# A change to a kernel

A Trainium2 kernel in raw Bass for eight cores. Each change is traced through the code before it is run; then its result is given, and at the end why.

## The inputs

From the reference program:

~~~python
D_MODEL = 1024
BATCH = 4
SEQ = 4096
DEPTH = 1
DEC_BATCH = 16
DEC_SEQ = 16
PAST_LEN = 4096
CHUNK = 64
D_MIX = D_MODEL
D_POOL = D_MIX // 2
D_CONV = D_MIX - D_POOL
POOL_WINDOWS = (2, 4, 8, 16)
N_POOL_GROUPS = len(POOL_WINDOWS)
POOL_GROUP = D_POOL // N_POOL_GROUPS
POOL_HIST = max(POOL_WINDOWS) - 1
CONV_WIDTH = 31
CONV_HIST = CONV_WIDTH - 1
D_IN = 2 * D_POOL + 3 * D_CONV
RMS_EPS = 1e-6
LN_EPS = 1e-5
kernel_name = "hymba_pool_conformer_stream"
def setup_inputs(seed: int = 0) -> dict:
    key = jax.random.key(seed)
    ks = jax.random.split(key, 16)
    f32 = jnp.float32
    nrm = lambda k, s: jax.random.normal(k, s, f32)
    return {
        'x_prompt': nrm(ks[0], (BATCH, SEQ, D_MODEL)),
        'x_sample': nrm(ks[1], (DEC_BATCH, DEC_SEQ, D_MODEL)),
        'cache_pool': nrm(ks[2], (DEPTH, DEC_BATCH, POOL_HIST, D_POOL)),
        'cache_conv': 0.5 * nrm(ks[3], (DEPTH, DEC_BATCH, CONV_HIST, D_CONV)),
        'norm_g': 1.0 + 0.05 * nrm(ks[4], (DEPTH, D_MODEL)),
        'w_in': nrm(ks[5], (DEPTH, D_MODEL, D_IN)) * D_MODEL ** -0.5,
        'pool_mix': nrm(ks[6], (DEPTH, N_POOL_GROUPS, POOL_GROUP, POOL_GROUP)) * POOL_GROUP ** -0.5,
        'pool_scale': 1.0 + 0.1 * nrm(ks[7], (DEPTH, D_POOL)),
        'dw_w': nrm(ks[8], (DEPTH, CONV_WIDTH, D_CONV)) * CONV_WIDTH ** -0.5,
        'dw_b': 0.02 * nrm(ks[9], (DEPTH, D_CONV)),
        'ln_g': 1.0 + 0.05 * nrm(ks[10], (DEPTH, D_CONV)),
        'ln_b': 0.02 * nrm(ks[11], (DEPTH, D_CONV)),
        'pw_w': nrm(ks[12], (DEPTH, D_CONV, D_CONV)) * D_CONV ** -0.5,
        'pw_b': 0.02 * nrm(ks[13], (DEPTH, D_CONV)),
        'w_out': nrm(ks[14], (DEPTH, D_MIX, D_MODEL)) * D_MIX ** -0.5,
        'final_g': 1.0 + 0.05 * nrm(ks[15], (D_MODEL,)),
    }
~~~

## The kernel

This version passes the check below. Parts that the changes do not touch are left out, as marked.

~~~python
import functools
from contextlib import ExitStack
import numpy as np
import concourse.bass as bass
import concourse.mybir as mybir
from concourse.bass_utils import run_bass_kernel_spmd
F32 = mybir.dt.float32
BF16 = mybir.dt.bfloat16
ALU = mybir.AluOpType
AF = mybir.ActivationFunctionType
class Sched:
    def __init__(self, nc):
# ... lines 13 to 20 left out
    def op(self, eng, fn, reads=(), writes=(), dma=None, batch=None):
# ... lines 22 to 38 left out
        if dma is not None and dma in self.last_dma and not same_batch:
            deps.add(self.last_dma[dma])
        deps.discard(idx)
        self.ops.append(dict(eng=eng, fn=fn, deps=deps, dma=dma, batch=batch))
# ... lines 43 to 53 left out
    def emit(self, stack):
# ... lines 55 to 59 left out
        cnt = {}
# ... lines 61 to 67 left out
        for i, o in enumerate(ops):
# ... lines 69 to 80 left out
            for sd, d in need.items():
                key = (o['eng'], sd)
                if waited.get(key, 0) < pos[d]:
                    waited[key] = pos[d]
                    w.append(d)
# ... lines 86 to 98 left out
        for st in cnt:
            nm = ('d_' + st[1]) if isinstance(st, tuple) else ('e_' + st)
            sems[st] = stack.enter_context(nc.semaphore(nm))
        nwait = 0
        for i, o in enumerate(ops):
            e = engs[o['eng']]
# ... lines 105 to 120 left out
NPH = 16
NQ = 4
TAU = 128
VT = 130
UT = 129
WINS = (2, 4, 8, 16)
NTAP = 31
NG = 64
GCH = 8
NCHUNK = 8
# ... lines 131 to 136 stand in the diff
        return nc.dram_tensor(name, list(shape), F32, kind="ExternalInput").ap()
    def dout(name, shape):
        return nc.dram_tensor(name, list(shape), F32, kind="ExternalOutput").ap()
    xp_d = din("xp", (2048, 1024))
    xh_d = din("xh", (64, 1024))
    cpool_d = din("cpool", (30, 512))
    cconv_d = din("cconv", (60, 512))
    win_d = din("w_in", (128, 20, 8, 128))
    wout_d = din("w_out", (128, 8, 1024))
    pww_d = din("pw_w", (128, 4, 512))
    pmw_d = din("pool_mix", (128, 4, 128))
    fg_d = din("final_g", (1, 1024))
    ng_d = din("norm_g", (1, 1024))
    rows_d = din("rows", (3, 512))
    wt_d = din("wtab", (128, NCHUNK, 384))
    pp_d = din("pp", (128, NPP))
# ... lines 153 to 155 left out
    sp_pool_d = dout("sp_pool", (15, 512))
    sp_conv_d = dout("sp_conv", (30, 512))
    ss_pool_d = dout("ss_pool", (30, 512))
    ss_conv_d = dout("ss_conv", (60, 512))
# ... lines 160 to 162 left out
    with ExitStack() as st:
        def at(off, name, shape, dt):
            n = 1
            for s_ in shape[1:]:
                n *= s_
            n *= 2 if dt == BF16 else 4
            off = (off + 31) // 32 * 32
            assert base + off + n <= top, (name, base + off + n, top)
            return nc.alloc_sbuf_tensor_at(name, list(shape), dt, offset=base + off), off + n
        o = 0
        HT, o = at(o, "HT", (128, NQ, 8, 512), BF16)
        z_win = o
        WIN, o = at(o, "WIN", (128, 20, 1024), BF16)
        WOUT, z = at(z_win, "WOUT", (128, 8, 1024), BF16)
        PWW, z = at(z, "PWW", (128, 4, 512), BF16)
# ... lines 178 to 185 left out
        z_u = o
        U, o = at(o, "U", (128, 4, NPH, UT), F32)
        CO, z = at(z_u, "CO", (128, NPH, 512), F32)
        assert z <= o
        z_a = o
        XA = []
        for k in range(4):
# ... lines 193 to 204 stand in the diff
        z_p = z
        PA, z = at(z, "PA", (128, NPH, UT), F32)
        PB, z = at(z, "PB", (128, NPH, UT), F32)
        o = max(o, z)
        SGC = [None, None]
        SGC[0], z = at(z_p, "SGC0", (128, 4, 512), F32)
        SGC[1], z = at(z, "SGC1", (128, 4, 512), F32)
        assert z <= o
        z_v = o
        VST = [None, None]
# ... lines 215 to 227 left out
        LT = [None, None, None]
        LT[0], z = at(z, "LT0", (128, 512), F32)
        LT[1], z = at(z, "LT1", (128, 512), F32)
        LT[2], z = at(z, "LT2", (128, 512), F32)
        assert z <= o
        z_w = o
        WT = [None, None, None]
# ... lines 235 to 242 stand in the diff
            XR[k], z = at(z, "XR%d" % k, (128, 1024), F32)
        LNO, z = at(z, "LNO", (128, 4, 512), BF16)
        o = max(o, z)
        GB, o = at(o, "GB", (128, 1024), F32)
        LNG, z = at(o - 4096, "LNG", (128, 512), F32)
        LNB, z = at(z, "LNB", (128, 512), F32)
        z_f = o
        STA, o = at(o, "STA", (64, 512), F32)
        STB, o = at(o, "STB", (64, 512), F32)
        FGB, z = at(z_f, "FGB", (128, 1024), F32)
        ID32, o = at(o, "ID32", (128, 128), F32)
        IDB, o = at(o, "IDB", (128, 128), BF16)
        PP, o = at(o, "PP", (128, NPP), F32)
        o = (o + 31) // 32 * 32
        NEGH, o = at(o, "NEGH", (128, 4), F32)
        STAT, o = at(o, "STAT", (128, 72), F32)
        BNS, o = at(o, "BNS", (128, 17, 6), F32)
        MV, o = at(o, "MV", (128, 17, 2), F32)
        RLN, o = at(o, "RLN", (128, 17), F32)
        o = (o + 31) // 32 * 32
        IOT, o = at(o, "IOT", (128, 16), F32)
        CNT, o = at(o, "CNT", (128, 16), F32)
        INV, o = at(o, "INV", (128, 4, 16), F32)
        T16, o = at(o, "T16", (128, 16), F32)
# ... lines 267 to 300 stand in the diff
            i = cnt['ps'] % 8
            cnt['ps'] += 1
            return i, 'PS%d' % i
        def r3(ap, a):
            return ap.rearrange("p (a b) -> p a b", a=a)
        def load(dst, src, key, chan, eng='sp', extra=()):
            S.op(eng, lambda e: e.dma_start(out=dst, in_=src), writes=[key] + list(extra), dma=chan)
        def act(out, in_, func, reads, writes, **kw):
            S.op('act', lambda e: e.activation(out=out, in_=in_, func=func, **kw), reads=reads, writes=writes)
        def tt(out, a, b, op, reads, writes, eng='dve'):
            S.op(eng, lambda e: e.tensor_tensor(out=out, in0=a, in1=b, op=op), reads=reads, writes=writes)
        def ts(out, a, s1, op0, reads, writes, s2=None, op1=None, eng='dve'):
            if op1 is None:
                S.op(eng, lambda e: e.tensor_scalar(out=out, in0=a, scalar1=s1, scalar2=None, op0=op0),
                     reads=reads, writes=writes)
            else:
                S.op(eng, lambda e: e.tensor_scalar(out=out, in0=a, scalar1=s1, scalar2=s2, op0=op0, op1=op1),
                     reads=reads, writes=writes)
        def stt(out, a, s, b, op0, op1, reads, writes):
            S.op('dve', lambda e: e.scalar_tensor_tensor(out=out, in0=a, scalar=s, in1=b, op0=op0, op1=op1),
                 reads=reads, writes=writes)
        def mm(out, lhsT, rhs, start, stop, reads, writes):
            S.op('pe', lambda e: e.matmul(out, lhsT=lhsT, rhs=rhs, start=start, stop=stop),
                 reads=reads, writes=writes)
        def tr(out, in_, ident, reads, writes):
            S.op('pe', lambda e: e.transpose(out=out, in_=in_, identity=ident), reads=reads, writes=writes)
        MU, MVB, MVA, MGP, MGC = 8, 0, 4, 12, 16
        wkey = {}
        def load_win(lo, hi, chan):
            for m in range(lo, hi):
                wkey[m] = 'WIN%d' % lo
            S.op('pool', lambda e: e.dma_start(out=WIN[:, lo:hi, :],
                                               in_=win_d[:, lo:hi].rearrange("p m k c -> p m (k c)")),
                 writes=['WIN%d' % lo], dma=chan)
        def wk(m, k):
# ... lines 336 to 343 stand in the diff
            return STAT[:, c:c + 1], 'ST%d' % c
        def rms(i, xt, xk, a, npart, junk, junkk):
            ss, ssk = stat(i, a)
            rs, rsk = stat(i, a + 1)
            S.op('act', lambda e: e.activation(out=junk, in_=xt, func=AF.Square, scale=1.0 / 32.0,
                                               accum_out=ss[0:npart, :]),
                 reads=[xk, 'STAT'], writes=[ssk, junkk])
            ts(ss[0:npart, :], ss[0:npart, :], EPS_RMS, ALU.add, [ssk], [ssk])
            tt(rs[0:npart, :], ss[0:npart, :], NEGH[0:npart, 0:1], ALU.pow, [ssk, 'NEGH', 'STAT'], [rsk], eng='pool')
            return rs, rsk
# ... lines 354 to 364 stand in the diff
            n = 64 if p == 'h' else 128
            h = hg_of[p]
            b, bk = psum()
            for k in range(8):
                tr(PSH[b][:, k * n:(k + 1) * n], HG[h][0:n, k * 128:(k + 1) * 128], IDB[0:n, 0:n],
                   ['HG%d' % h, 'IDB'], [bk])
            if p == 'h':
                act(HTH[:], r3(PSH[b][:, 0:512], 8), AF.Copy, [bk], ['HTH'])
            else:
                q, pq = p // 4, p % 4
                act(HT[:, q, :, pq * 128:(pq + 1) * 128], r3(PSH[b], 8), AF.Copy, [bk], ['HT%d' % p])
        def proj(q, m):
            b, bk = psum()
            if q == 'h':
                n = 64 if m < 12 else 32
                for k in range(8):
                    mm(PSB_[b][:, 0:n], wk(m, k), HTH[:, k, 0:n], k == 0, k == 7, [wkey[m], 'HTH'], [bk])
            else:
                hk = ['HT%d' % (4 * q + j) for j in range(4)]
                for k in range(8):
                    mm(PSB_[b][:], wk(m, k), HT[:, q, k, :], k == 0, k == 7, [wkey[m]] + hk, [bk])
            return PSB_[b], bk
        def u_unit(q, c):
            acc, bk = proj(q, MU + c)
            if q == 'h':
                act(US[:, c, :, 16:32], r3(acc[:, 0:32], 2), AF.Copy, [bk], ['USn%d' % c])
                act(U[:, c, :, 0:1], acc[:, 32:64].rearrange("p (a b) -> p a b", b=2)[:, :, 1:2], AF.Copy,
# ... lines 392 to 397 stand in the diff
                act(THH[:, c, :], acc[:, 0:64], AF.Tanh, [bk], ['THH%d' % c], scale=0.5)
                acc2, bk2 = proj(q, MVA + c)
                stt(VS32[:, c, :, 32:48], r3(THH[:, c, 0:32], 2), 1.0, r3(acc2[:, 0:32], 2), ALU.add, ALU.mult,
                    [bk2, 'THH%d' % c], ['VSn%d' % c])
                stt(VH[:, c, :, :], THH[:, c, 32:64].rearrange("p (a b) -> p a b", b=2), 1.0,
                    acc2[:, 32:64].rearrange("p (a b) -> p a b", b=2), ALU.add, ALU.mult,
                    [bk2, 'THH%d' % c], ['VH%d' % c])
                return
            t = cnt['th'] % 2
            cnt['th'] += 1
            act(TH[t][:], acc[:], AF.Tanh, [bk], ['TH%d' % t], scale=0.5)
            acc2, bk2 = proj(q, MVA + c)
            s = q % 2
            th3, ac3 = r3(TH[t][:], 4), r3(acc2[:], 4)
            stt(VST[s][:, c, :, 2:VT], th3, 1.0, ac3, ALU.add, ALU.mult, [bk2, 'TH%d' % t], ['VST%dc%d' % (s, c)])
            v32 = V32T[:, c, :].rearrange("p (t a) -> p a t", t=2)[:, 4 * q:4 * q + 4, :]
            stt(v32, th3[:, :, 126:128], 1.0, ac3[:, :, 126:128], ALU.add, ALU.mult,
                [bk2, 'TH%d' % t], ['V32T%d_%d' % (q, c)])
        def v_halo(q):
            s = q % 2
            S.op('pool', lambda e: e.tensor_copy(out=VST[s][:, :, :, 0:2], in_=VH[:, :, 4 * q:4 * q + 4, :]),
                 reads=['VH%d' % c for c in range(4)], writes=['VST%dh' % s])
        def v_shuffle(q):
            s = q % 2
            S.op('sp', lambda e: e.dma_start(
                out=vd_d[q].rearrange("(c p) x -> p c x", p=128), in_=VST[s][:].rearrange("p c a x -> p c (a x)")),
                reads=['VST%dc%d' % (s, c) for c in range(4)] + ['VST%dh' % s], writes=['VD%d' % q], dma='vw%d' % s)
            S.op('sp', lambda e: e.dma_start(
                out=VS[32 * q:32 * q + 32, :, :],
                in_=vd_d[q].rearrange("(g j) (a x) -> (j a) g x", j=8, a=4)),
                reads=['VD%d' % q], writes=['VS%d' % q], dma='vr%d' % s)
        def add(out, a, b, rd, wr):
            tt(out, a, b, ALU.add, rd, wr)
        def pool_init():
            for t, k in ((PA, 'PA'), (PB, 'PB')):
                S.op('dve', lambda e, t=t: e.memset(t[:, :, 0:1], 0.0), writes=[k])
        def pool_group(c):
            uk = ['U%dq%d' % (c, q) for q in range(4)] + ['U%dh' % c]
            u3 = U[:, c]
# ... lines 437 to 440 left out
            def level(dst, dk, src, sk, k):
                add(dst[:, k:16, :], src[:, k:16, :], src[:, 0:16 - k, :], sk, [dk])
                add(dst[:, 0:k, 1:UT], src[:, 0:k, 1:UT], src[:, 16 - k:16, 0:TAU], sk, [dk])
            def last(src, sk):
                stt(PL[:, c, :, :], src[:, :, 1:UT], 1.0 / WINS[c], u3[:, :, 1:UT], ALU.mult, ALU.subtract,
                    sk + uk, ['PL%d' % c])
                tt(T16[:], src[:, :, 1:2].rearrange("p a b -> p (a b)"), INV[:, c, :], ALU.mult,
                   sk + ['INV%d' % c], ['T16'])
                tt(PL[:, c, :, 0:1].rearrange("p a b -> p (a b)"), T16[:],
                   u3[:, :, 1:2].rearrange("p a b -> p (a b)"), ALU.subtract, ['T16'] + uk, ['PL%d' % c])
            n = 0
            while k < WINS[c]:
                dst, dk = bufs[n % 2]
                n += 1
                items.append(functools.partial(level, dst, dk, src, sk, k))
                src, sk = dst, [dk]
                k *= 2
            items.append(functools.partial(last, src, sk))
            return items
        def pool_sample():
            for m, w in enumerate(WINS):
# ... lines 462 to 464 left out
                bufs = [(PSA, 'PSA'), (PSB, 'PSB')]
# ... lines 466 to 476 left out
                stt(r3(PLS[:, m, :], 2), src[:, :, 16:32], 1.0 / w, us[:, :, 16:32], ALU.mult, ALU.subtract,
                    sk + uk, ['PLS%d' % m])
        def gp_unit(q, c):
            acc, bk = proj(q, MGP + c)
            b, pk = psum()
            if q == 'h':
                act(SGPH[:, c, :], acc[:, 0:32], AF.Silu, [bk], ['SGPH%d' % c])
                mm(PSB_[b][:, 0:32], PMW[:, c, :], PLS[:, c, :], True, True, ['PMW', 'PLS%d' % c], [pk])
                stt(MIXPH[:, c, :], PSB_[b][:, 0:32], PP[:, c:c + 1], SGPH[:, c, :], ALU.mult, ALU.mult,
                    [pk, 'PP', 'SGPH%d' % c], ['MIXPH%d' % c])
                return
            s = cnt['sgp'] % 3
            cnt['sgp'] += 1
            act(SGP[s][:], acc[:], AF.Silu, [bk], ['SGP%d' % s])
            plq = PL[:, c, 4 * q:4 * q + 4, :].rearrange("p a b -> p (a b)")
            mm(PSB_[b][:], PMW[:, c, :], plq, True, True, ['PMW', 'PL%d' % c], [pk])
            stt(plq, PSB_[b][:], PP[:, c:c + 1], SGP[s][:], ALU.mult, ALU.mult,
                [pk, 'PP', 'SGP%d' % s], ['MIXP%d_%d' % (q, c)])
# ... lines 495 to 512 stand in the diff
            for hf in range(2):
                b, bk = psum()
                for gl in range(4):
                    g = ch * 8 + hf * 4 + gl
                    for bb in range(3):
                        mm(PSB_[b][:, gl * 128:(gl + 1) * 128], VS[:, g, 2 - bb:2 - bb + 128],
                           WT[s][:, (hf * 4 + gl) * 3 + bb, :], bb == 0, bb == 2,
                           vsk + ['WT%d_%d' % (s, j) for j in range(8)], [bk])
                c0 = (ch * 8 + hf * 4) * 8
                tt(CO[:, :, c0:c0 + 32].rearrange("p t (g j) -> p t g j", j=8),
                   PSB_[b][:].rearrange("p (g t j) -> p t g j", g=4, j=8),
                   DWB[:, c0:c0 + 32].rearrange("p (g j) -> p g j", j=8).unsqueeze(1).to_broadcast([128, 16, 4, 8]),
                   ALU.add, [bk, 'DWB'], ['CO%d_%d' % (ch, hf)])
        cok = ['CO%d_%d' % (ch, hf) for ch in range(8) for hf in range(2)]
        def conv_sample():
            for c in range(4):
                dw = PP[:, 21 + 31 * c:21 + 31 * c + 31]
                for s in range(2):
                    row = VS32[:, c, s, 2:33]
                    win = bass.AP(row.tensor, row.offset, [list(row.ap[0]), [1, 16], [1, NTAP]])
                    tt(PRODS[:, s], win, dw.unsqueeze(1).to_broadcast([128, 16, NTAP]), ALU.mult,
                       ['VSn%d' % c, 'VSh%d' % c, 'PP'], ['PRS'])
                S.op('dve', lambda e, c=c: e.tensor_reduce(
                    out=COS[:, c, :], in_=PRODS[:].rearrange("p s t k -> p (s t) k"),
                    axis=mybir.AxisListType.X, op=ALU.add),
                    reads=['PRS'], writes=['CS%d' % c])
                ts(COS[:, c, :], COS[:, c, :], 0.5, ALU.mult, ['CS%d' % c, 'PP'], ['CS%d' % c],
                   s2=PP[:, 4 + c:5 + c], op1=ALU.add)
        def ln_stats(q):
            for p in range(4 * q, 4 * q + 4):
                S.op('dve', lambda e, p=p: e.bn_stats(out=BNS[:, p, :], in_=CO[:, p, :]),
                     reads=cok, writes=['BNS%d' % p])
            for p in range(4 * q, 4 * q + 4):
                S.op('dve', lambda e, p=p: e.bn_aggr(out=MV[:, p, :], in_=BNS[:, p, :]),
                     reads=['BNS%d' % p], writes=['MV%d' % q])
            ln_rs(MV[:, 4 * q:4 * q + 4, 1:2].rearrange("p a b -> p (a b)"), RLN[:, 4 * q:4 * q + 4], 'MV%d' % q,
                  'RLN%d' % q, 128, 4)
        def ln_rs(var, rs, mk, rk, n, w):
            ts(rs, var, EPS_LN, ALU.add, [mk], [rk])
            tt(rs, rs, NEGH[0:n, 0:w], ALU.pow, [rk, 'NEGH'], [rk], eng='pool')
        def ln_apply_p(q, pq):
            p = 4 * q + pq
            ln_tile(CO[:, p, :], MV[:, p, 0:1], RLN[:, p:p + 1], 128, LNO[:, pq, :], 'LNO%d' % pq,
                    cok + ['MV%d' % q], 'RLN%d' % q)
        def ln_apply(q):
            for pq in range(4):
                ln_apply_p(q, pq)
        def ln_h():
            b, bk = psum()
            for c in range(4):
                tr(PSB_[b][0:32, c * 128:(c + 1) * 128], COS[:, c, :], ID32[:], ['CS%d' % c, 'ID32'], [bk])
            S.op('dve', lambda e: e.bn_stats(out=BNS[0:32, 16, :], in_=PSB_[b][0:32, :]), reads=[bk], writes=['BNS16'])
            S.op('dve', lambda e: e.bn_aggr(out=MV[0:32, 16, :], in_=BNS[0:32, 16, :]), reads=['BNS16'],
                 writes=['MVh'])
            ln_rs(MV[0:32, 16, 1:2], RLN[0:32, 16:17], 'MVh', 'RLNh', 32, 1)
            ln_tile(PSB_[b][0:32, :], MV[0:32, 16, 0:1], RLN[0:32, 16:17], 32, LNOH[:], 'LNOH', [bk, 'MVh'], 'RLNh')
        def lno_trans_h():
            b, bk = psum()
            for c in range(4):
                tr(PSH[b][:, c * 32:(c + 1) * 32], LNOH[:, c * 128:(c + 1) * 128], IDB[0:32, 0:32],
                   ['LNOH', 'IDB'], [bk])
            act(LNOTH[:].rearrange("p a b -> p (a b)"), PSH[b][:, 0:128], AF.Copy, [bk], ['THLNO'])
# ... lines 575 to 581 left out
        def lno_trans(q):
            for cc in range(2):
                b, bk = psum()
                for c in range(2):
                    for pq in range(4):
                        tr(PSH[b][:, c * 512 + pq * 128:c * 512 + pq * 128 + 128],
                           LNO[:, pq, (cc * 2 + c) * 128:(cc * 2 + c + 1) * 128], IDB[:],
                           ['LNO%d' % pq, 'IDB'], [bk])
                act(LNOT[:, cc * 2:cc * 2 + 2, :].rearrange("p a b -> p (a b)"), PSH[b], AF.Copy, [bk],
                    ['LNOT%d' % cc])
        def pw(q):
            s = q if q == 'h' else q % 2
            n = 32 if q == 'h' else 512
            src = LNOTH if q == 'h' else LNOT
            for m in range(4):
                b, bk = psum()
                for c in range(4):
                    mm(PSB_[b][:, 0:n], PWW[:, c, m * 128:(m + 1) * 128], src[:, c, 0:n], c == 0, c == 3,
                       ['PWW', 'THLNO' if q == 'h' else 'LNOT%d' % (c // 2)], [bk])
                dst = MIXCH[:, m, :] if q == 'h' else MIXC[s][:, m, :]
                sg = SGCH[:, m, :] if q == 'h' else SGC[s][:, m, :]
                stt(dst, PSB_[b][:, 0:n], PP[:, 8 + m:9 + m], sg, ALU.add, ALU.mult,
                    [bk, 'PP', ('SGCH_%d' % m if q == 'h' else 'SGC%s_%d' % (s, m))], [('MIXCH_%d' % m if q == 'h' else 'MIXC%s_%d' % (s, m))] )
        def gc_unit(q, m):
            acc, bk = proj(q, MGC + m)
            if q == 'h':
                act(SGCH[:, m, :], acc[:, 0:32], AF.Silu, [bk], ['SGCH_%d' % m])
            else:
                act(SGC[q % 2][:, m, :], acc[:], AF.Silu, [bk], ['SGC%d_%d' % (q % 2, m)])
        def load_xr(p):
            s = p % 4
            load(XR[s][:], xt_d[p], 'XR%d' % s, 'xr%d' % s, 'sp')
        def out_mm(p, nh):
            b, bk = psum()
            n = 32 if p == 'h' else 128
            for e_ in range(8):
# ... lines 618 to 620 left out
                else:
                    q, pq = p // 4, p % 4
# ... lines 623 to 627 left out
            xr, xk = (XH[0:32, :], 'XH') if p == 'h' else (XR[p % 4][:], 'XR%d' % (p % 4))
            tt(xr[:, nh * 512:(nh + 1) * 512], PSB_[b][0:n, :], xr[:, nh * 512:(nh + 1) * 512], ALU.add,
               [bk, xk], [xk])
        def fin(p):
            n = 32 if p == 'h' else 128
            i = 16 if p == 'h' else p
            xr, xk = (XH[0:32, :], 'XH') if p == 'h' else (XR[p % 4][:], 'XR%d' % (p % 4))
            return rms(i, xr, xk, 2, n, JUNKB[0:n, :], 'JUNKB')
        def fin2(p, rs, rsk):
            n = 32 if p == 'h' else 128
            xr, xk = (XH[0:32, :], 'XH') if p == 'h' else (XR[p % 4][:], 'XR%d' % (p % 4))
            stt(xr, xr, rs[0:n, :], FGB[0:n, :], ALU.mult, ALU.mult, [xk, rsk, 'FGB'], [xk])
            if p == 'h':
                S.op('sp', lambda e: e.dma_start(out=ys_d, in_=xr), reads=[xk], writes=['o_ys'], dma='st_s')
            else:
                S.op('sp', lambda e: e.dma_start(
                    out=yp_d.rearrange("(t p) d -> p t d", p=NPH)[p], in_=xr),
                    reads=[xk], writes=['o_yp%d' % p], dma='st%d' % (p % 4))
        def state_rows(src, nrows, scale, dst, stg, stgk, reads, okey, chan):
            b, bk = psum()
            for c in range(4):
                tr(PSB_[b][0:nrows, c * 128:(c + 1) * 128], src(c), ID32[:], reads(c) + ['ID32'], [bk])
            act(stg[0:nrows, :], PSB_[b][0:nrows, :], AF.Copy, [bk], [stgk], scale=scale)
            S.op('sp', lambda e: e.dma_start(out=dst, in_=stg[0:nrows, :]), reads=[stgk], writes=[okey], dma=chan)
        def state_out(kind):
            if kind == 'ss_pool':
# ... lines 654 to 657 left out
            elif kind == 'ss_conv':
# ... lines 659 to 662 left out
            elif kind == 'sp_pool':
                state_rows(lambda c: U[:, c, 1:16, TAU:UT].rearrange("p a b -> p (a b)"), 15, 1.0, sp_pool_d,
                           STA, 'STA', lambda c: ['U%dq%d' % (c, q) for q in range(4)], 'o_spp', 'st_a')
            else:
                state_rows(lambda c: V32T[:, c, 2:32], 30, 0.5, sp_conv_d, STB, 'STB',
                           lambda c: ['V32T%d_%d' % (q, c) for q in range(4)], 'o_spc', 'st_b')
        def cache_prep():
            for m in range(4):
                b, bk = psum()
                tr(PSB_[b][:, 0:30], STA[0:30, m * 128:(m + 1) * 128], ID32[0:30, 0:30], ['STA', 'ID32'], [bk])
                act(US[:, m, :, 1:16], r3(PSB_[b][:, 0:30], 2), AF.Copy, [bk], ['USh%d' % m])
            for c in range(4):
                b, bk = psum()
                tr(PSB_[b][:, 0:60], STB[0:60, c * 128:(c + 1) * 128], ID32[0:60, 0:60], ['STB', 'ID32'], [bk])
# ... lines 677 to 779 stand in the diff
            for _ in range(n):
# ... lines 781 to 864 stand in the diff
        info = S.emit(st)
        info['sbuf'] = base + o_end
        info['top'] = top
    return nc, info
_CACHE = {}
def _get_program():
# ... lines 871 to 873 left out
def _pack_pp(inp, pos0):
# ... lines 875 to 884 left out
    pp[:, 21:145] = dw.T.reshape(4, 128, NTAP).transpose(1, 0, 2).reshape(128, 4 * NTAP)
    return pp
def _wtab(dw):
    w = np.zeros((512, 96), np.float32)
    w[:, 32:32 + NTAP] = np.asarray(dw, np.float32).T
# ... lines 890 to 894 left out
    p = np.arange(NPH)
    k = 30 + s[:, None, None] - p[None, None, :] - 16 * b[None, :, None]
    ch = 8 * g[None, :] + j[:, None]
    t = w[ch[:, :, None, None], 32 + k[:, None, :, :]]
    return np.ascontiguousarray(t.reshape(128, NCHUNK, 384))
def kernel(**inputs):
# ... lines 901 to 938 left out
    sp_pool = np.empty((1, 4, 15, 512), np.float32)
    sp_conv = np.empty((1, 4, 30, 512), np.float32)
    ss_pool = np.empty((1, 16, 15, 512), np.float32)
    ss_conv = np.empty((1, 16, 30, 512), np.float32)
# ... lines 943 to 952 left out
~~~

## The check

Each version is built for the chip and then run in the instruction-level simulator with its race detector on. The run must end, and the outputs must be finite and agree with the reference within bounds. A version can fail by a data race, a semaphore race, a deadlock, NaN or inf, wrong values, a read of memory that it has not written, or a refusal by the build. The simulator fills memory that was never written with NaN and refuses most reads of bytes that still belong to an earlier tile.

## Change 1, to the kernel above

~~~diff
--- before.py
+++ after.py
@@ -131,6 +131,8 @@
 EPS_RMS = 1e-6
 EPS_LN = 1e-5
 NPP = 145
+NHG = 4
+NXA = 8
 def build_program():
     nc = bass.Bass("TRN2", target_bir_lowering=False)
     def din(name, shape):
@@ -193,12 +195,10 @@
             t, o = at(o, "XA%d" % k, (128, 1024), F32)
             XA.append(t)
         HG = []
-        for k in range(3):
+        for k in range(NHG):
             t, o = at(o, "HG%d" % k, (128, 1024), BF16)
             HG.append(t)
-        JUNKA, o = at(o, "JUNKA", (128, 1024), BF16)
         THH, o = at(o, "THH", (128, 4, 64), F32)
-        PRODS, o = at(o, "PRODS", (128, 2, 16, NTAP), F32)
         PSA, o = at(o, "PSA", (128, 2, 32), F32)
         PSB, o = at(o, "PSB", (128, 2, 32), F32)
         PL, z = at(z_a, "PL", (128, 4, NPH, TAU), BF16)
@@ -235,8 +235,12 @@
         for k in range(3):
             WT[k], o = at(o, "WT%d" % k, (128, 24, 128), BF16)
         WTAB = [None, None]
-        WTAB[0], o = at(o, "WTAB0", (128, 24, 16), BF16)
-        WTAB[1], o = at(o, "WTAB1", (128, 24, 16), BF16)
+        WTAB[0], o = at(o, "WTAB0", (128, 24, 16), F32)
+        WTAB[1], o = at(o, "WTAB1", (128, 24, 16), F32)
+        z = z_w
+        for k in range(4, NXA):
+            t, z = at(z, "XA%d" % k, (128, 1024), F32)
+            XA.append(t)
         XR = [None] * 4
         z = z_w
         for k in range(4):
@@ -267,34 +271,40 @@
         V32T, o = at(o, "V32T", (128, 4, 32), F32)
         VH, o = at(o, "VH", (128, 4, 16, 2), BF16)
         XH, o = at(o, "XH", (64, 1024), F32)
+        ONE, o = at(o, "ONE", (1, 128), F32)
         HTH, o = at(o, "HTH", (128, 8, 64), BF16)
         US, o = at(o, "US", (128, 4, 2, 32), F32)
         VS32, o = at(o, "VS32", (128, 4, 2, 48), F32)
         PLS, o = at(o, "PLS", (128, 4, 32), BF16)
         PMW, o = at(o, "PMW", (128, 4, 128), BF16)
-        SGPH, o = at(o, "SGPH", (128, 4, 32), F32)
-        SGCH, o = at(o, "SGCH", (128, 4, 32), F32)
-        COS, o = at(o, "COS", (128, 4, 32), F32)
-        MIXPH, o = at(o, "MIXPH", (128, 4, 32), BF16)
-        MIXCH, o = at(o, "MIXCH", (128, 4, 32), BF16)
-        LNOTH, o = at(o, "LNOTH", (128, 4, 32), BF16)
+        z = 2048
+        SGPH, z = at(z, "SGPH", (128, 4, 32), F32)
+        SGCH, z = at(z, "SGCH", (128, 4, 32), F32)
+        COS, z = at(z, "COS", (128, 4, 32), F32)
+        MIXPH, z = at(z, "MIXPH", (128, 4, 32), BF16)
+        MIXCH, z = at(z, "MIXCH", (128, 4, 32), BF16)
+        LNOTH, z = at(z, "LNOTH", (128, 4, 32), BF16)
+        PRODS, z = at(8192, "PRODS", (128, 2, 16, NTAP), F32)
         o_end = o
         PSB_ = [st.enter_context(nc.psum_tensor("PS%d" % s, [128, 512], F32)) for s in range(8)]
         PSH = [p.bitcast(BF16)[:] for p in PSB_]
         S = Sched(nc)
-        k_win = ['WIN%d' % m for m in (0, 2, 4, 6, 8, 10)]
+        k_win = ['WIN%d' % m for m in range(12)]
         k_u = ['U%dq%d' % (c, q) for c in range(4) for q in range(4)] + ['U%dh' % c for c in range(4)]
-        k_a = ['XA0', 'XA1', 'XA2', 'XA3', 'HG0', 'HG1', 'HG2', 'JUNKA', 'PRS', 'PSA', 'PSB'] + \
+        k_a = ['XA%d' % k for k in range(NXA)] + ['HG%d' % k for k in range(NHG)] + ['PSA', 'PSB'] + \
             ['THH%d' % c for c in range(4)]
         k_v = ['VST%dc%d' % (s, c) for s in range(2) for c in range(4)] + ['VST0h', 'VST1h', 'TH0', 'TH1']
         k_w = ['WT%d_%d' % (s, j) for s in range(3) for j in range(8)] + ['WTAB0', 'WTAB1']
+        k_h0 = ['HT%d' % p for p in range(4)]
         for new, olds in (
                 ('WOUT', k_win), ('PWW', k_win), ('DWB', k_win),
                 ('MIXC', ['VS%d' % q for q in range(4)]), ('CO', k_u),
                 ('PL', k_a), ('PA', k_a), ('PB', k_a), ('SGC', ['PA', 'PB']),
                 ('SGP', k_v), ('LT', k_v), ('LNO', k_v + ['SGP0', 'SGP1', 'SGP2'] + k_w), ('XR', k_w),
+                ('WT', ['XA%d' % k for k in range(4, NXA)]),
                 ('LNG', ['GB']), ('LNB', ['GB']), ('FGB', ['STA', 'STB']),
-                ('JUNKB', ['HT%d' % p for p in range(4)])):
+                ('JUNKB', k_h0), ('SGPH', k_h0), ('SGCH', k_h0), ('CS', k_h0), ('MIXPH', k_h0),
+                ('MIXCH', k_h0), ('THLNO', k_h0), ('PRS', ['HT%d' % p for p in range(4, 8)])):
             S.over.append((new, olds))
         cnt = dict(ps=0, hg=0, th=0, sgp=0, lt=0)
         def psum():
@@ -336,8 +346,14 @@
             return WIN[:, m, k * 128:(k + 1) * 128]
         xt_d = xp_d.rearrange("(t p) d -> p t d", p=NPH)
         def load_x(p, eng='sp'):
-            s = p % 4
+            s = p % NXA
             load(XA[s][:], xt_d[p], 'XA%d' % s, 'xa%d' % s, eng)
+        def gain():
+            S.op('dve', lambda e: e.memset(ONE[:], 1.0), writes=['ONE'])
+            for hf in range(2):
+                b, bk = psum()
+                mm(PSB_[b][:], ONE[:], XH[0:1, hf * 512:(hf + 1) * 512], True, True, ['ONE', 'GROW'], [bk])
+                act(GB[:, hf * 512:(hf + 1) * 512], PSB_[b][:], AF.Copy, [bk], ['GB'])
         hg_of = {}
         def stat(i, kind):
             c = i * 4 + kind
@@ -354,11 +370,11 @@
         def pre(p):
             n = 64 if p == 'h' else 128
             i = 16 if p == 'h' else p
-            xt = XH[0:64, :] if p == 'h' else XA[p % 4][:]
-            xk = 'XH' if p == 'h' else 'XA%d' % (p % 4)
-            rs, rsk = rms(i, xt, xk, 0, n, JUNKA[0:n, :], 'JUNKA')
-            h = cnt['hg'] % 3
+            xt = XH[0:64, :] if p == 'h' else XA[p % NXA][:]
+            xk = 'XH' if p == 'h' else 'XA%d' % (p % NXA)
+            h = cnt['hg'] % NHG
             cnt['hg'] += 1
+            rs, rsk = rms(i, xt, xk, 0, n, HG[h][0:n, :], 'HG%d' % h)
             hg_of[p] = h
             stt(HG[h][0:n, :], xt, rs[0:n, :], GB[0:n, :], ALU.mult, ALU.mult, [xk, rsk, 'GB'], ['HG%d' % h])
         def trans(p):
@@ -392,6 +408,17 @@
                     [bk], ['U%dh' % c])
             else:
                 act(U[:, c, 4 * q:4 * q + 4, 1:UT], r3(acc[:], 4), AF.Copy, [bk], ['U%dq%d' % (c, q)])
+        def u_first():
+            bs = [psum() for _ in range(4)]
+            def tile(j):
+                for c in range(4):
+                    for k in range(8):
+                        mm(PSB_[bs[c][0]][:, j * 128:(j + 1) * 128], wk(MU + c, k),
+                           HT[:, 0, k, j * 128:(j + 1) * 128], k == 0, k == 7, [wkey[MU + c], 'HT%d' % j], [bs[c][1]])
+            def out():
+                for c in range(4):
+                    act(U[:, c, 0:4, 1:UT], r3(PSB_[bs[c][0]][:], 4), AF.Copy, [bs[c][1]], ['U%dq0' % c])
+            return tile, out
         def v_unit(q, c):
             acc, bk = proj(q, MVB + c)
             if q == 'h':
@@ -495,18 +522,14 @@
         def load_wt(ch):
             S.op('pool', lambda e: e.dma_start(out=WTAB[ch % 2][:].rearrange("p a b -> p (a b)"), in_=wt_d[:, ch, :]),
                  writes=['WTAB%d' % (ch % 2)], dma='wtab%d' % (ch % 2))
-        def build_wt(ch, eng):
+        def build_wt(ch):
             s = ch % 3
-            if eng == 'pool':
-                for j in range(8):
-                    ts(WT[s][:].rearrange("p a (b j) -> p (a b) j", j=8)[:, :, j:j + 1].rearrange("p a b -> p (a b)"),
-                       WTAB[ch % 2][:].rearrange("p a b -> p (a b)"), PP[:, 13 + j:14 + j], ALU.mult,
-                       ['PP', 'WTAB%d' % (ch % 2)], ['WT%d_%d' % (s, j)], eng='pool')
-            else:
-                tt(WT[s][:].rearrange("p a (b j) -> p (a b) j", j=8),
-                   WTAB[ch % 2][:].rearrange("p a b -> p (a b)").unsqueeze(2).to_broadcast([128, 384, 8]),
-                   PP[:, 13:21].unsqueeze(1).to_broadcast([128, 384, 8]), ALU.mult,
-                   ['PP', 'WTAB%d' % (ch % 2)], ['WT%d_%d' % (s, j) for j in range(8)])
+            for j in range(8):
+                act(WT[s][:].rearrange("p a (b j) -> p (a b) j", j=8)[:, :, j:j + 1].rearrange("p a b -> p (a b)"),
+                    WTAB[ch % 2][:].rearrange("p a b -> p (a b)"), AF.Copy, ['PP', 'WTAB%d' % (ch % 2)],
+                    ['WT%d_%d' % (s, j)], scale=PP[:, 13 + j:14 + j])
+            if ch + 2 < NCHUNK:
+                load_wt(ch + 2)
         vsk = ['VS%d' % q for q in range(4)]
         def conv_chunk(ch):
             s = ch % 3
@@ -677,103 +700,98 @@
                 act(VS32[:, c, :, 2:32], r3(PSB_[b][:, 0:60], 2), AF.Copy, [bk],
                     ['VSh%d' % c], scale=2.0)
         JUNKB = at(0, "JUNKB", (128, 1024), BF16)[0]
-        load_win(8, 10, 'w0')
-        load_win(10, 12, 'w1')
-        load_win(0, 2, 'w2')
-        load_win(4, 6, 'w3')
-        load_win(2, 4, 'w4')
-        load_win(6, 8, 'w5')
+        S.op('pool', lambda e: e.memset(NEGH[:], -0.5), writes=['NEGH'])
+        S.op('pool', lambda e: e.memset(STAT[:], 0.0), writes=['STAT'])
+        for m in (8, 9, 10, 11):
+            load_win(m, m + 1, 'w%d' % (m % 4))
+        for m in (0, 4, 1, 5, 2, 6, 3, 7):
+            load_win(m, m + 1, 'w%d' % m)
         load(ID32[:], id_d, 'ID32', 'c_id')
+        load(XH[0:1, :], ng_d, 'GROW', 'c_gb')
         load_x(0)
-        load(XH[:], xh_d, 'XH', 'c_xh', 'act')
         load_x(1, 'act')
-        load(GB[:], ng_d.partition_broadcast(128), 'GB', 'c_gb')
-        load(PP[:], pp_d, 'PP', 'c_pp')
         load_x(2)
         load_x(3, 'act')
+        S.op('sp', lambda e: e.dma_start(out=PP[:], in_=pp_d), writes=['PP'], dma='c_pp')
+        load_x(4)
+        load_x(5, 'act')
+        S.op('dve', lambda e: e.tensor_copy(out=IDB[:], in_=ID32[:]), reads=['ID32'], writes=['IDB'])
+        gain()
+        load(XH[:], xh_d, 'XH', 'c_xh', 'sp', ['GROW'])
+        load_x(6)
+        load_x(7, 'act')
         load(STA[0:30, :], cpool_d, 'STA', 'c_sta')
         load(STB[0:60, :], cconv_d, 'STB', 'c_stb')
-        S.op('pool', lambda e: e.memset(NEGH[:], -0.5), writes=['NEGH'])
-        S.op('pool', lambda e: e.memset(STAT[:], 0.0), writes=['STAT'])
+        for p in range(8, 12):
+            load_x(p)
         S.op('pool', lambda e: e.iota(IOT[:], [[1, 16]], base=0, channel_multiplier=0,
                                       allow_small_or_imprecise_dtypes=True), writes=['IOT'])
-        S.op('pool', lambda e: e.dma_start(out=PMW[:], in_=pmw_d), writes=['PMW'], dma='w6')
-        load_wt(0)
-        load_wt(1)
-        S.op('dve', lambda e: e.tensor_copy(out=IDB[:], in_=ID32[:]), reads=['ID32'], writes=['IDB'])
-        pre('h')
+        S.op('pool', lambda e: e.dma_start(out=PMW[:], in_=pmw_d), writes=['PMW'], dma='w8')
+        load_win(12, 16, 'w9')
+        load_win(16, 20, 'w10')
+        utile, uout = u_first()
         pre(0)
+        trans(0)
         pre(1)
-        trans('h')
-        trans(0)
+        utile(0)
         trans(1)
         pre(2)
+        utile(1)
+        trans(2)
         pre(3)
-        trans(2)
+        utile(2)
         trans(3)
-        for p in range(4, 8):
+        utile(3)
+        uout()
+        pre('h')
+        pre(4)
+        trans('h')
+        v_unit(0, 0)
+        pre(5)
+        for c in range(4):
+            u_unit('h', c)
+        trans(4)
+        v_unit('h', 0)
+        v_unit(0, 1)
+        pre(6)
+        trans(5)
+        v_unit('h', 1)
+        v_unit(0, 2)
+        pre(7)
+        trans(6)
+        v_unit('h', 2)
+        v_unit(0, 3)
+        trans(7)
+        v_unit('h', 3)
+        v_halo(0)
+        v_shuffle(0)
+        for p in range(12, 16):
             load_x(p)
+        for c in range(4):
+            u_unit(1, c)
+            pre(8 + c)
+            if c >= 1:
+                trans(8 + c - 1)
+        cache_prep()
+        trans(11)
         ts(CNT[:], IOT[:], PP[:, 12:13], ALU.add, ['IOT', 'PP'], ['CNT'], s2=1.0, op1=ALU.add)
         for m, w in enumerate(WINS):
             ts(INV[:, m, :], CNT[:], float(w), ALU.min, ['CNT'], ['INV%d' % m])
             S.op('dve', lambda e, m=m: e.reciprocal(out=INV[:, m, :], in_=INV[:, m, :]),
                  reads=['INV%d' % m], writes=['INV%d' % m])
         for c in range(4):
-            u_unit('h', c)
-            u_unit(0, c)
-        cache_prep()
-        for j in range(4, 6):
-            pre(j)
-        v_unit('h', 0)
-        v_unit(0, 0)
-        trans(4)
-        pre(6)
-        v_unit('h', 2)
-        v_unit('h', 1)
-        v_unit(0, 1)
-        trans(5)
-        pre(7)
-        for p in range(8, 12):
-            load_x(p)
-        v_unit('h', 3)
-        v_halo(0)
-        trans(6)
-        v_unit(0, 2)
-        trans(7)
-        v_unit(0, 3)
-        v_shuffle(0)
-        pool_sample()
-        for c in range(4):
-            u_unit(1, c)
-            pre(8 + c)
-            if c >= 1:
-                trans(8 + c - 1)
-        load_win(12, 16, 'w2')
-        load_win(16, 20, 'w3')
-        build_wt(0, 'pool')
-        v_halo(1)
-        for p in range(12, 16):
-            load_x(p)
-        conv_sample()
-        v_unit(1, 0)
-        trans(11)
-        v_unit(1, 1)
-        for c in range(4):
             u_unit(2, c)
             pre(12 + c)
             if c >= 1:
                 trans(12 + c - 1)
-        v_unit(1, 2)
+        v_halo(1)
+        v_unit(1, 0)
         trans(15)
-        v_unit(1, 3)
-        v_shuffle(1)
+        v_unit(1, 1)
         for c in (3, 2, 1, 0):
             u_unit(3, c)
-        load(LNG[:], rows_d[0:1, :].partition_broadcast(128), 'LNG', 'c_gb')
-        load(LNB[:], rows_d[1:2, :].partition_broadcast(128), 'LNB', 'c_pp')
-        state_out('ss_pool')
-        state_out('ss_conv')
-        state_out('sp_pool')
+        load_wt(0)
+        load_wt(1)
         pool_init()
         pg = iter([x for c in (3, 2, 1, 0) for x in pool_group(c)])
         def pooling(n):
@@ -781,84 +799,104 @@
                 f = next(pg, None)
                 if f is not None:
                     f()
+        v_unit(1, 2)
+        pooling(1)
+        v_unit(1, 3)
+        v_shuffle(1)
+        pooling(1)
+        load(LNG[:], rows_d[0:1, :].partition_broadcast(128), 'LNG', 'c_gb')
+        load(LNB[:], rows_d[1:2, :].partition_broadcast(128), 'LNB', 'c_pp')
         v_halo(2)
-        build_wt(1, 'pool')
-        load_wt(2)
         for c in range(4):
             v_unit(2, c)
-            pooling(2)
+            if c in (0, 2):
+                build_wt(c // 2)
+            pooling(1)
         v_shuffle(2)
         v_halo(3)
-        build_wt(2, 'pool')
-        load_wt(3)
+        state_out('ss_pool')
         for c in range(4):
             v_unit(3, c)
-            pooling(2)
+            if c == 0:
+                build_wt(2)
+            pooling(1)
         v_shuffle(3)
-        state_out('sp_conv')
         load(DWB[:], rows_d[2:3, :].partition_broadcast(128), 'DWB', 'c_sta')
-        load(FGB[:], fg_d.partition_broadcast(128), 'FGB', 'c_stb')
-        S.op('pool', lambda e: e.dma_start(out=PWW[:], in_=pww_d), writes=['PWW'], dma='w6')
+        S.op('pool', lambda e: e.dma_start(out=PWW[:], in_=pww_d), writes=['PWW'], dma='w8')
         S.op('pool', lambda e: e.dma_start(out=WOUT[:], in_=wout_d), writes=['WOUT'], dma='w4')
-        for c in (3, 2, 1, 0):
-            gp_unit(0, c)
-            pooling(2)
-        for c in range(4):
-            gp_unit('h', c)
+        for q in range(4):
+            gp_unit(q, 3)
+            pooling(1)
+        state_out('ss_conv')
+        state_out('sp_pool')
+        for q in range(4):
+            gp_unit(q, 2)
+            pooling(1)
+        pooling(20)
         ch = 0
-        for q in (1, 2):
-            for c in range(4):
+        for c in (1, 0):
+            for q in range(4):
                 conv_chunk(ch)
                 if ch + 3 < NCHUNK:
-                    build_wt(ch + 3, 'dve' if ch % 2 == 0 else 'pool')
-                    if ch + 4 < NCHUNK:
-                        load_wt(ch + 4)
+                    build_wt(ch + 3)
                 ch += 1
                 gp_unit(q, c)
+        state_out('sp_conv')
+        load(FGB[:], fg_d.partition_broadcast(128), 'FGB', 'c_stb')
         for p in range(4):
             load_xr(p)
         ln_stats(0)
+        for m in range(4):
+            gc_unit(0, m)
+        ln_apply(0)
         for c in range(4):
-            gp_unit(3, c)
-        ln_apply(0)
-        ln_h()
+            gp_unit('h', c)
+            gc_unit('h', c)
+        ln_stats(1)
         for m in range(4):
-            gc_unit('h', m)
-            gc_unit(0, m)
+            gc_unit(1, m)
         lno_trans(0)
-        lno_trans_h()
-        ln_stats(1)
-        pw('h')
         pw(0)
+        ln_apply_p(1, 0)
+        ln_apply_p(1, 1)
+        conv_sample()
         pend = None
+        def fin_pend():
+            fin2(*pend)
+            if pend[0] != 'h' and pend[0] + 4 < NPH:
+                load_xr(pend[0] + 4)
         for q in range(4):
-            if q < 3:
-                for m in range(4):
-                    gc_unit(q + 1, m)
             for pq in range(4):
                 p = 4 * q + pq
                 out_mm(p, 0)
                 if pend is not None:
-                    fin2(*pend)
-                    if pend[0] != 'h' and pend[0] + 4 < NPH:
-                        load_xr(pend[0] + 4)
+                    fin_pend()
                 out_mm(p, 1)
                 pend = (p,) + fin(p)
-                if q < 3:
-                    ln_apply_p(q + 1, pq)
-                    if pq == 3:
-                        lno_trans(q + 1)
-                        if q < 2:
-                            ln_stats(q + 2)
-            if q == 0:
+                if q < 2:
+                    gc_unit(q + 2, pq)
+                if pq == 2 and q < 3:
+                    lno_trans(q + 1)
+                if q < 3 and pq < 2:
+                    ln_apply_p(q + 1, pq + 2)
+                if q < 2 and pq == 1:
+                    ln_stats(q + 2)
+                if q < 2 and pq >= 2:
+                    ln_apply_p(q + 2, pq - 2)
+                if q == 0 and pq == 2:
+                    ln_h()
+                if q == 0 and pq == 3:
+                    lno_trans_h()
+                if q == 1 and pq == 0:
+                    pw('h')
+            if q == 1:
                 out_mm('h', 0)
-                fin2(*pend)
-                load_xr(pend[0] + 4)
+                fin_pend()
                 out_mm('h', 1)
                 pend = ('h',) + fin('h')
             if q < 3:
                 pw(q + 1)
-        fin2(*pend)
+        fin_pend()
         outs = ['o_ys', 'o_ssp0', 'o_ssp1', 'o_ssc0', 'o_ssc1', 'o_spp', 'o_spc']
         outs += ['o_yp%d' % p for p in range(NPH)]
         S.op('sp', None, reads=outs)
~~~

### Trace

1. The diff in order.
   - Constants `NHG = 4`, `NXA = 8`.
   - SBUF: four HG slots; JUNKA goes; PRODS moves to offset 8192; WTAB becomes F32; XA4..XA7 are laid at `z_w`; ONE is added; SGPH, SGCH, COS, MIXPH, MIXCH and LNOTH move to offset 2048.
   - Keys: `k_win` has 12 names, `k_a` has new names, and there are overlap rows for WT and the moved tiles.
   - `load_x` uses `p % NXA`. `gain()` builds GB by matmul. `pre` uses HG as the junk output. `u_first` adds a four-bank first projection.
   - `build_wt` moves to ScalarE and calls `load_wt(ch + 2)`.
   - Both parts of the main sequence are rewritten.

2. Do the moved small tiles overwrite live HT data? HT is at offset 0, and one q takes 8*512*2 = 8192 bytes.
   - JUNKB is 0..2047, SGPH 2048..2559, SGCH to 3071, COS to 3583, MIXPH to 3839, MIXCH to 4095, LNOTH to 4351. All lie in q 0, keys HT0..HT3, which `k_h0` names.
   - PRODS is 2*16*31*4 = 3968 bytes from 8192, inside q 1, and its row names HT4..HT7.
   - The last q 0 readers are `gc_unit(0, m)`, issued before `gp_unit('h', c)`. The last q 1 readers are `gc_unit(1, m)`, issued before `conv_sample()`. The overlap rows order them.

3. Do XA4..XA7 collide with WT or WTAB? WT0..WT2 take 3*6144 = 18432 bytes from `z_w`; four XA tiles take 16384. WTAB0 starts at 18432, clear of them. The added `('WT', [...])` row covers the three WT tiles, and `pre(15)`, the last reader of XA7, precedes `build_wt(0)`. LNO covers 16384..20479, over WT2 and part of both WTAB tiles; `k_w` carries those names.

4. Does `gain` read written bytes?
   - `load(XH[0:1, :], ng_d, 'GROW', ...)` fills the row, and the matmul reads 'ONE' and 'GROW'.
   - The full XH load later names 'GROW' as an extra write, so it waits for both matmuls.
   - Operands are fp32 on one partition, with 512 fp32 columns, one bank. Both GB halves are written. LNG and LNB later name GB.

5. Do the banks of `u_first` survive the transposes between its tiles?
   - `gain` takes banks 0 and 1, then `bs` takes 2, 3, 4, 5.
   - `trans(0)` takes 6, `trans(1)` 7, `trans(2)` 0, `trans(3)` 1. The next, `trans('h')`, takes 2, but `uout()` is issued before it and the bank key orders the pair.
   - Within bank 2, tile j=0 finishes k=0..7 before j=1 starts. The start flag clears written bits and not data, as the Trainium skill's PSUM page says, so columns 0..127 keep their sums. This closes.

6. Is HG safe as the Square output? `rms(..., HG[h][0:n, :], 'HG%d' % h)` writes under the HG key, then the `stt` overwrites it under the same key, ordered ScalarE to VectorE. At `pre(3)` slot 3 is used; `pre('h')` returns to slot 0, whose `trans(0)` was issued earlier. The last, `pre(15)`, is the seventeenth use and takes slot 0 behind `trans(11)`.

7. `build_wt`: eight activations with `scale=PP[:, 13 + j:14 + j]`, a [128,1] fp32 operand, which ScalarE takes. WTAB slots: `load_wt(0)` and `load_wt(1)` come first; `build_wt(0)` then issues `load_wt(2)` on slot 0 after its own reads. In the middle, `build_wt(3)` follows `conv_chunk(0)`, so WT0 is free. `build_wt(7)` issues no further load. No fault.

8. Pooling counts: groups of windows 16, 8, 4, 2 give 5, 4, 3, 2 items. Ten items have run before `gp_unit(0, 3)`, which needs 5. Four more make 14 before `gp_unit(0, 2)`. CO starts after `pooling(20)` and after `state_out('sp_pool')`, so U is free.

9. LNO rotation: `ln_apply_p(1, 0)` and `(1, 1)` precede the loop, and `(1, 2)`, `(1, 3)` run at pq 0 and 1, so `lno_trans(1)` at pq 2 has all four. `(2, 0)`, `(2, 1)` follow at pq 2 and 3, after it. Q 1 repeats this. `ln_stats(2)` at pq 1 precedes `(2, 0)`. SGC[0] is rewritten by `gc_unit(2, 0)` after `pw(0)`. No fault.

10. Which removed calls return?
   - `conv_sample()` returns before the output loop, `cache_prep()` after the u(1) loop, `state_out('sp_conv')` and both `v_shuffle` calls return, and `ln_h`, `lno_trans_h` and `pw('h')` return at q 0 and q 1.
   - The line `pool_sample()` is removed after `v_shuffle(0)`. The added lines contain no `pool_sample()`. The hunks cover old lines 677..779 and 781..864, and old line 780 is a loop header, so the issuing sequence is printed whole. Only the `def pool_sample():` remains.

11. Does anything read what it wrote? Its body writes PLS: `stt(r3(PLS[:, m, :], 2), ...` under 'PLS%d', one m of 0..3 at a time. No other printed line writes PLS. The new sequence still runs `gp_unit('h', c)` for c = 0..3, and each issues `mm(PSB_[b][:, 0:32], PMW[:, c, :], PLS[:, c, :], True, True, ['PMW', 'PLS%d' % c], [pk])`. The scheduler finds no writer for 'PLS0', so there is no wait and no refusal from a dependency. PLS has its own allocation between VS32 and PMW, with no alias that could fill it. Its 4*32*2 = 256 bytes per partition are unwritten when TensorE reads them.

12. What follows: the simulator fills such bytes with NaN. The product goes through the `stt` into MIXPH, which belongs to the sample mix that `out_mm('h', ...)` serves, so NaN would reach `ys` if the run went on. The first event is the read by the matmul itself.

13. Weighed: steps 2 to 9 found no race, stall or misuse of an operand, and growth in space is small. The unwritten PLS read in `gp_unit('h', 0)` is certain on every schedule. The expected report is a read of never-written memory, with NaN as the nearest alternative label.

Verdict before the run: it reads memory that it has not written, or goes out of bounds (chance of passing: 3 in 100).

### Result

The version read memory that it had not written, or went out of bounds.

~~~text
RuntimeError: Attempt to read data for sbuf tensor PLS_120 (id: 83) accessed memory that's uninitialized
~~~

## Trying a fix

Steps 10 and 11 found this fault: the message's uninitialized tensor PLS_120 is PLS, which only pool_sample() writes and whose call the diff dropped. The repair issues pool_sample() after cache_prep() and before pool_init(), because PSA and PSB lie under the later PL, PA and PB.

~~~diff
--- before.py
+++ after.py
@@ -780,4 +780,5 @@
             S.op('dve', lambda e, m=m: e.reciprocal(out=INV[:, m, :], in_=INV[:, m, :]),
                  reads=['INV%d' % m], writes=['INV%d' % m])
+        pool_sample()
         for c in range(4):
             u_unit(2, c)
~~~

Every input written before this call in the passing kernel is again issued before it: the US projections and cache_prep(). PLS is then filled long before gp_unit('h', 0), and PSA and PSB finish before any PL, PA or PB write. No space, bank or DMA is added. The remaining risk is a second fault in the rewritten output loop or the aliases, which the early stop hid; the trace found none there. Chance of passing: 88 in 100.

The patched version gave wrong values.

~~~text
output 0 (4, 4096, 1024): relative error 3.264e-01 (under 2e-2 is asked for); farthest at (3, 2784, 845): 1.3045454025268555 for -1.7495993375778198
output 1 (16, 16, 1024): relative error 1.897e-03 (under 2e-2 is asked for); farthest at (9, 11, 853): -0.1726774275302887 for -0.16296736896038055
output 2 (1, 4, 15, 512): relative error 6.241e-01 (under 2e-2 is asked for); farthest at (0, 2, 0, 211): 3.4279701709747314 for -2.485581636428833
output 3 (1, 4, 30, 512): relative error 6.299e-01 (under 2e-2 is asked for); farthest at (0, 0, 0, 230): -1.3554803133010864 for 2.614531993865967
output 4 (1, 16, 15, 512): relative error 2.356e-03 (under 2e-2 is asked for); farthest at (0, 14, 2, 180): 0.23819425702095032 for 0.24853447079658508
output 5 (1, 16, 30, 512): relative error 1.911e-03 (under 2e-2 is asked for); farthest at (0, 11, 27, 239): 0.32832804322242737 for 0.32046806812286377
~~~

### A second try, on top of the first

The first fault is gone: the sample outputs 1, 4 and 5 agree. Prompt outputs 0, 2 and 3 now show a second fault that the stop on PLS had hidden. With NXA = 8, load_x(8) to load_x(11) fill XA0 to XA3, and the added loop over range(8, 12) is issued before pre(0) to pre(3). The scheduler follows issue order, so those calls read x tiles 8 to 11 and HT0 to HT3 hold the wrong tokens. No race is reported, as each access is ordered. Three of 15 pool rows and six of 30 conv rows come from tiles 0 to 3; unrelated values give sqrt(0.4), about 0.63, near 0.6241 and 0.6299. In output 0, 2784 - 2048 = 736 is a multiple of 16, tile 0. The loads must follow pre(3); range(12, 16) already follows pre(7).

~~~diff
--- before.py
+++ after.py
@@ -723,6 +723,4 @@
         load(STA[0:30, :], cpool_d, 'STA', 'c_sta')
         load(STB[0:60, :], cconv_d, 'STB', 'c_stb')
-        for p in range(8, 12):
-            load_x(p)
         S.op('pool', lambda e: e.iota(IOT[:], [[1, 16]], base=0, channel_multiplier=0,
                                       allow_small_or_imprecise_dtypes=True), writes=['IOT'])
@@ -740,4 +738,6 @@
         trans(2)
         pre(3)
+        for p in range(8, 12):
+            load_x(p)
         utile(2)
         trans(3)
~~~

Each of the four loads now overwrites its slot only after the pre of the tile eight earlier, and pre(8) to pre(11) still come later. The SP queue gains waits on finished reads only, with no cycle, since every dependency points to an earlier issue. No space or bank changes. Output 0 could still hide an error in the reordered output loop, but its slots for LNO, SGC, MIXC and XR check out, so that risk weighs little. Chance of passing: 94 in 100.

The patched version passed the check.

The last run confirms both repairs together: all six outputs are within bounds; the patched version was not run on a chip. The run of the first try had already shown the restored call alone to be enough for the sample outputs. The body of `pool_sample()` and the dependency rule in `Sched.op` are partly left out, so the claims about its inputs and about issue order rest in part on unprinted lines; the runs agree with them. The first try placed PSA and PSB under PL, PA and PB; by the printed sizes they lie under PB alone, which does not change where the call may stand. The moved loads were not tested without it. The patch cures both faults. It gives up only the early issue of four loads and keeps `NXA = 8`.

## Why change 1 failed

Two rules decide the case. The first is the checker's, shown by its message: a plain matmul may not read SBUF that was never written. The call `pool_sample()` after `v_shuffle(0)` kept it before the change. A chip would be harmed too: by the code, the matmul would take leftover bytes in place of the pooled sample values, and they reach MIXPH. That is not run.

The second rule is the scheduler's, borne out by the last run: a reader takes the value of the latest write issued before it. A load into a rotating slot must therefore be issued after the readers of the tile it replaces. The key orders the accesses as issued, so the race detector has nothing to report. Before the change, XA had four slots, and tiles 4 to 7 and 8 to 11 were each loaded only after the `pre` calls of the four tiles before them.

The trace in hindsight. The forecast of the trace was right. Steps 10 and 11 decided it. Step 13 left NaN open as an alternative label, and the message settles it: the refusal is of the read itself.

Step 3 is false in one detail, "over WT2 and part of both WTAB tiles": WTAB0 is 18432..19967, wholly inside LNO's 16384..20479, and only WTAB1, from 19968, is covered in part. `k_w` names both, so nothing changes.

Step 13 is false in saying that "growth in space is small". By the printed sizes the end of the layout falls by 768 bytes per partition: the region at `z_w` grows by 1024 and ONE adds 512, while the six small tiles moved over HT free 2304. Nothing in the verdict changes.

Step 8 rests on left-out lines for the first `k` in `pool_group`.

The trace missed the second fault in change 1. Step 1 notes that `load_x` uses `p % NXA`, but no step compares the place of each load with the `pre` of the tile eight earlier. The first try missed it too and looked for a hidden fault in the output loop and the aliases. Its run gave finite but wrong prompt outputs, and the patched version, with the four loads after `pre(3)`, passed.

To carry over. When a change rewrites a long issuing sequence, match every removed helper call against the added lines, and for each one missing find who else writes the tile it filled before that tile's next reader. For each load into a rotating slot, check also that it is issued after the last reader of the tile it replaces.
